# A change to a kernel

A Trainium2 kernel in Tile for eight cores. Each change is traced through the code before it is run; then its result is given, and at the end why.

## The inputs

From the reference program:

~~~python
D_MODEL = 1024
BATCH = 1
SEQ = 512
DEPTH = 2
GRID_W = 64
N_MEM = 256
HEAD_DIM = 64
NA_HEADS = 6
NA_KH = 8
NA_KW = 16
DIL_PAIRS = ((128, 1), (512, 4), (2048, 16))
DIL_HEADS_PER_GROUP = 2
DIL_HEADS = 6
MEM_HEADS = 4
D_A = 384
D_B = 384
D_B_OUT = 128
D_M = 256
N_BRANCH = 3
D_IN = 3 * D_A + 3 * D_B + D_M + N_BRANCH * D_MODEL
D_FF = 2816
CONV_W = 3
Q_BLOCK = 128
RMS_EPS = 1e-6
NEG_INF = -1e30
kernel_name = 'hybrid_na_dilated_mem_encoder'
_drawn_inputs = setup_float32
def setup_float32(seed: int = 0) -> dict:
    key = jax.random.key(0)
    ks = jax.random.split(key, 20)
    f32 = jnp.float32
    def nrm(k, shape, scale):
        return jax.random.normal(k, shape, f32) * scale
    def gain(k, shape):
        return 1.0 + 0.05 * jax.random.normal(k, shape, f32)
    return {
        'x': nrm(ks[0], (BATCH, SEQ, D_MODEL), 1.0),
        'mem': nrm(ks[1], (BATCH, N_MEM, D_MODEL), 1.0),
        'mem_norm_g': gain(ks[2], (D_MODEL,)),
        'g_pre_mix': gain(ks[3], (DEPTH, D_MODEL)),
        'w_in': nrm(ks[4], (DEPTH, D_MODEL, D_IN), D_MODEL ** -0.5),
        'rpb_na': nrm(ks[5], (DEPTH, NA_HEADS, 2 * NA_KH - 1, 2 * NA_KW - 1), 0.5),
        'w_mem_kv': nrm(ks[6], (DEPTH, D_MODEL, 2 * D_M), D_MODEL ** -0.5),
        'b_gate': nrm(ks[7], (DEPTH, N_BRANCH, D_MODEL), 0.1),
        'w_br_a': nrm(ks[8], (DEPTH, D_A, D_MODEL), D_A ** -0.5),
        'w_br_b': nrm(ks[9], (DEPTH, D_B_OUT, D_MODEL), D_B_OUT ** -0.5),
        'w_br_m': nrm(ks[10], (DEPTH, D_M, D_MODEL), D_M ** -0.5),
        'w_out': nrm(ks[11], (DEPTH, D_MODEL, D_MODEL), D_MODEL ** -0.5),
        'g_post_mix': gain(ks[12], (DEPTH, D_MODEL)),
        'g_pre_ffn': gain(ks[13], (DEPTH, D_MODEL)),
        'w_up': nrm(ks[14], (DEPTH, D_MODEL, 2 * D_FF), D_MODEL ** -0.5),
        'conv_w': nrm(ks[15], (DEPTH, CONV_W, 2 * D_FF), CONV_W ** -0.5),
        'conv_b': nrm(ks[16], (DEPTH, 2 * D_FF), 0.02),
        'w_down': nrm(ks[17], (DEPTH, D_FF, D_MODEL), D_FF ** -0.5),
        'g_post_ffn': gain(ks[18], (DEPTH, D_MODEL)),
    }
def setup_float32(seed=0):
    import zlib
    import numpy as np
    out = dict(_drawn_inputs(seed))
    spreads = {}
    factors = {}
    for name, (base, spread) in spreads.items():
        noise = np.random.default_rng([zlib.crc32(name.encode()), seed]).standard_normal(out[name].shape)
        drawn = base * np.exp(spread * noise) if base else spread * noise
        out[name] = __import__('jax').numpy.asarray(drawn.astype(out[name].dtype))
    for name, factor in factors.items():
        out[name] = (out[name] * factor).astype(out[name].dtype)
    return out
def setup_inputs():
    return {k: jnp.asarray(v).astype(jnp.bfloat16) for k, v in setup_float32(0).items()}
~~~

## The kernel

This version passes the check below. Parts that the changes do not touch are left out, as marked.

~~~python
import ml_dtypes
import numpy as np
import concourse.bass as bass
from concourse import mybir
BF = mybir.dt.bfloat16
F32 = mybir.dt.float32
ACTF = mybir.ActivationFunctionType
ALU = mybir.AluOpType
D = 1024
S = 512
EPS = 1e-6
NEG = -1e30
FF = 2816
FC = 352
GROUPS = [list(range(8))]
LNEXP = "natural_log_exp_and_others"
EXPTANH = "exp_and_others"
GELU = "gelu_apprx_tanh_and_others"
def input_shard_spec():
    return {"x": (None, ("core_a", "core_b", "hbm"), None)}
def _tables():
    p = np.arange(128)
# ... lines 23 to 28 left out
    mask = np.zeros((8, 128, 15, 64), np.float32)
# ... lines 30 to 35 left out
    pc = np.zeros((8, 128, 8), np.float32)
# ... lines 37 to 47 left out
def kernel(tc, ins, outs):
# ... lines 49 to 51 left out
    pc_d = nc.inline_tensor(pc_np, name="pctab")
# ... lines 53 to 55 left out
    with ExitStack() as es:
        wp = es.enter_context(tc.sbuf_pool(name="wp", bufs=1))
        cp = es.enter_context(tc.sbuf_pool(name="cp", bufs=1))
# ... lines 59 to 62 left out
        dp = es.enter_context(tc.tile_pool(name="dp", bufs=1, space=bass.MemoryType.DRAM))
        pm = es.enter_context(tc.psum_pool(name="pm", bufs=4))
        pt = es.enter_context(tc.psum_pool(name="pt", bufs=2))
        pv = es.enter_context(tc.psum_pool(name="pv", bufs=1))
        pg = es.enter_context(tc.psum_pool(name="pg", bufs=1))
        def ptile(pool):
            return pool.tile([128, 512], F32, name={id(pm): "pmt", id(pt): "ptp", id(pv): "pvt", id(pg): "pgt"}[id(pool)])
        def ttile():
            return ptile(pt)[:].bitcast(BF)
        acts, tables = [], []
        def behind(ins, before, why):
            tc.add_manual_dep(ins.ins, before.ins.name, mybir.DependencyInfo(mybir.DependencyClass.NoSync, mybir.DependencyReason.DATA), reason=why)
        loads = []
        def ld(out, in_):
            d = nc.sync.dma_start(out=out, in_=in_)
            if loads:
                behind(d, loads[-1], "load order")
            loads.append(d)
            return d
        def act(*args, **kw):
            a = nc.scalar.activation(*args, **kw)
            if tables:
                behind(a, tables[-1], "table")
            acts.append(a)
            return a
        def table(name):
            t = nc.scalar.preload_act_table_set(name)
            for a in acts:
                behind(t, a, "table")
            if tables and not acts:
                behind(t, tables[-1], "table")
            acts.clear()
            tables.append(t)
        v3 = lambda t: t.rearrange("p (k t) -> p k t", t=64)
        table(LNEXP)
        x_sb = cp.tile([64, D], BF, name="x_sb")
        ld(x_sb[:], ins["x"][0, :, :])
        idb = cp.tile([128, 128], BF, name="idb")
        nc.scalar.dma_start(out=idb[:], in_=id_d[:, :])
        mem_sb = cp.tile([128, 2, D], BF, name="mem_sb")
        ld(mem_sb[:], ins["mem"][0, :, :].rearrange("(a p) d -> p a d", p=128))
        vec0 = cp.tile([24, 128], BF, name="vec0")
        nc.scalar.dma_start(out=vec0[0:16, :], in_=ins["g_pre_mix"][:, :].rearrange("l (k c) -> (l k) c", c=128))
        nc.scalar.dma_start(out=vec0[16:24, :], in_=ins["mem_norm_g"][:].rearrange("(k c) -> k c", c=128))
        vec1 = cp.tile([128, 128], BF, name="vec1")
        nc.gpsimd.memset(vec1[:], 0.0)
        vrows = {"g_post_mix": 0, "g_pre_ffn": 16, "g_post_ffn": 32}
        pid = nc.sync.partition_id()
# ... lines 111 to 113 left out
        L = 64 + 930 * 2 + 64
        zb = cp.tile([64, 64], BF, name="zb")
        nc.gpsimd.memset(zb[:], 0.0)
        scr = dp.tile([64, L], BF, name="scr")
        h0 = (pid % 3) * 2
        def load_rpb(l):
            src = ins["rpb_na"][l, bass.ds(h0, 2), :, :].rearrange("h a b -> (h a b)").unsqueeze(0).to_broadcast([64, 930])
            ld(scr[:, 64 + 930 * l:64 + 930 * (l + 1)], src)
            if l == 1:
                ld(scr[:, L - 64:L], zb[:])
            else:
                ld(scr[:, 0:64], zb[:])
                ld(scr[:, 994:1058], zb[:])
        wqkv, wg, wup, wbr, wout, wmkv, wdn = {}, {}, {}, {}, {}, {}, {}
        def load_qkv(l, after=None):
            t = wp.tile([128, 3, 8, 128], BF, name="wqkv")
            if after is not None:
                after(t[0:1, 0, 0, 0:1])
            for i in range(3):
                if l == 0 and i == 2:
                    break
                ld(t[:, i, :, :], ins["w_in"][l, :, bass.ds(qcol + i * 384, 128)].rearrange("(k p) c -> p k c", p=128))
            wqkv[l] = t
        def load_gates(l):
            t = wp.tile([128, 8, 384], BF, name="wg")
            ld(t[:], ins["w_in"][l, :, bass.ds(pid * 384 + 2560, 384)].rearrange("(k p) c -> p k c", p=128))
            wg[l] = t
        def load_mid(l, after):
            t = wp.tile([128, 6, D], BF, name="wbr")
            after(t[0:1, 0, 0:1])
            ld(t[:, 0:3, :], ins["w_br_a"][l, :, :].rearrange("(k p) c -> p k c", p=128))
            ld(t[:, 3, :], ins["w_br_b"][l, :, :])
            ld(t[:, 4:6, :], ins["w_br_m"][l, :, :].rearrange("(k p) c -> p k c", p=128))
            wbr[l] = t
            t = wp.tile([128, 8, D], BF, name="wout")
            for j in range(4):
                ld(t[:, 2 * j:2 * j + 2, :], ins["w_out"][l, 256 * j:256 * j + 256, :].rearrange("(k p) c -> p k c", p=128))
            wout[l] = t
        def load_ffn(l, after):
            t = wp.tile([128, 2, 8, FC], BF, name="wup")
            after(t[0:1, 0, 0, 0:1])
            for half in range(2):
                ld(t[:, half, :, :], ins["w_up"][l, :, bass.ds(pid * FC + half * FF, FC)].rearrange("(k p) c -> p k c", p=128))
            wup[l] = t
            t = wp.tile([128, 3, D], BF, name="wdn")
            for j in range(3):
                n = 128 if j < 2 else 96
                ld(t[0:n, j, :], ins["w_down"][l, bass.ds(pid * FC + 128 * j, n), :])
            wdn[l] = t
        def load_mkv(l, after=None):
            t = wp.tile([128, 2, 8, 128], BF, name="wmkv")
            if after is not None:
                after(t[0:1, 0, 0, 0:1])
            for i in range(2):
                ld(t[:, i, :, :], ins["w_mem_kv"][l, :, bass.ds(last * 128 + i * 256, 128)].rearrange("(k p) c -> p k c", p=128))
            wmkv[l] = t
# ... lines 170 to 172 left out
        rp = cp.tile([128, 2, 15, 64], BF, name="rp")
        nc.gpsimd.memset(rp[:], 0.0)
        def load_rp(l):
            for h in range(2):
                off = 64 + 930 * l + 465 * h + 15
                for a in range(2):
                    skew = bass.AP(tensor=base.tensor, offset=base.offset + off, ap=[[L - 1, 64], [31, 15 - a], [1, 64]])
                    ld(rp[64 * a:64 * a + 64, h, a:15, :], skew)
        eps = cp.tile([128, 1], F32, name="eps")
        nc.vector.memset(eps[:], EPS)
        ones = cp.tile([128, 128], BF, name="ones")
        nc.vector.memset(ones[:], 1.0)
        vi = wp.tile([128, 960], mybir.dt.int32, name="wup")
        nc.gpsimd.iota(vi[:], [[1, 960]], base=-448, channel_multiplier=-1)
        def gexpand(ncols, rows, name, src):
            t = cp.tile([128, ncols, 64], BF, name=name)
            nc.vector.tensor_copy(t[:], src[:, rows:rows + ncols].unsqueeze(2).to_broadcast([128, ncols, 64]))
            return t
        gps = ttile()
        nc.tensor.transpose(gps[:, 0:24], vec0[:], idb[0:24, 0:24])
        mgv = cp.tile([128, 8], F32, name="mgv")
# ... lines 194 to 196 left out
        g1 = cp.tile([128, 8], F32, name="g1")
        nc.vector.tensor_copy(g1[:], gps[:, 8:16])
        gx["g_pre_mix", 1] = cp.tile([128, 8, 64], BF, name="gpm1")
        nc.gpsimd.tensor_copy(gx["g_pre_mix", 1][:], g1[:].unsqueeze(2).to_broadcast([128, 8, 64]))
        KC = 4
        def warm(n, rhs, late=None):
            ps = ptile(pt)
            for _ in range(n):
                m = nc.tensor.matmul(ps[:, 0:rhs.shape[1]], lhsT=idb[:], rhs=rhs, start=True, stop=True, skip_group_check=True)
                if late is not None:
                    behind(m, late, "idle work")
        def gather(make_h, nwarm=30):
            ev, hs = [], []
            for c in range(2):
                h = a2.tile([128, KC * 64], BF, name="h")
                make_h(c, h)
                hs.append(h)
                ev.append(ap.tile([128, KC, 512], BF, name=f"ev{c}"))
            with tc.collective(replica_groups=GROUPS, shared_outs=[e[:] for e in ev], sems=2) as cc:
                incs = [cc.remote_dma_broadcast_einops(ev[c][:], v3(hs[c][:]), remote_sem=cc.sems[c], repeat="R p k t -> S p k (R t)") for c in range(2)]
                for c in range(2):
                    cc.wait_inc(cc.sems[c], incs[c], acquire=[ev[c][:]])
            def after(region):
                behind(nc.gpsimd.tensor_copy(region, hs[1][0:1, 0:1]), cc.triggers[-1], "load window")
            warm(nwarm, hs[0][:, 0:128])
            return (lambda k: ev[k // KC][:, k % KC, :]), after
        sx = cp.tile([64, 1], F32, name="sx")
        junk = cp.tile([64, D], BF, name="junk")
        act(junk[:], x_sb[:], ACTF.Square, accum_out=sx[:])
        act(sx[:], sx[:], ACTF.Ln, bias=eps[0:64, :], scale=1.0 / D)
        xexp = act(sx[:], sx[:], ACTF.Exp, scale=-0.5)
        xs = cp.tile([64, D], BF, name="xs")
        nc.vector.tensor_scalar(xs[:], x_sb[:], sx[:], None, op0=ALU.mult)
        xps = ttile()
        for k in range(8):
            nc.tensor.transpose(xps[:, k * 64:(k + 1) * 64], xs[:, k * 128:(k + 1) * 128], idb[0:64, 0:64])
        def h_first(c, h):
            nc.vector.tensor_tensor(v3(h[:]), v3(xps[:, c * 256:(c + 1) * 256]), gx["g_pre_mix", 0][:, c * KC:(c + 1) * KC, :], op=ALU.mult)
        hx, after = gather(h_first, 12)
        mask = cp.tile([128, 960], BF, name="mask")
        after(mask[0:1, 0:1])
        ld(mask[:], mask_d[bass.ds(pid * 128, 128), :])
        pc = cp.tile([128, 8], F32, name="pc")
        ld(pc[:], pc_d[bass.ds(pid * 128, 128), :])
        load_rp(0)
        load_mkv(0)
        ld(wqkv[0][:, 2, :, :], ins["w_in"][0, :, bass.ds(qcol + 768, 128)].rearrange("(k p) c -> p k c", p=128))
        load_gates(0)
        emb = cp.tile([8, 256], BF, name="emb")
        ld(emb[:], em_d[:, :])
        memT = cp.tile([128, 8, 256], BF, name="memT")
        mn = wp.tile([128, 2, D], BF, name="wout")
        ms = cp.tile([128, 2], F32, name="ms")
        for a in range(2):
            mj = wp.tile([128, D], BF, name="wbr")
            behind(act(mj[:], mem_sb[:, a, :], ACTF.Square, accum_out=ms[:, a:a + 1]), xexp, "x first")
        act(ms[:], ms[:], ACTF.Ln, bias=eps[:], scale=1.0 / D)
        mexp = act(ms[:], ms[:], ACTF.Exp, scale=-0.5)
        issued = [mexp]
        def lda(out, in_):
            d = nc.scalar.dma_start(out=out, in_=in_)
            behind(d, issued[-1], "after the memory's norm")
            issued.append(d)
        pida = nc.scalar.partition_id()
        for nm in ("g_post_mix", "g_pre_ffn", "g_post_ffn"):
            lda(out=vec1[vrows[nm]:vrows[nm] + 16, :], in_=ins[nm][:, :].rearrange("l (k c) -> (l k) c", c=128))
        for l in range(2):
            lda(out=vec1[72 + 3 * l:75 + 3 * l, :], in_=ins["b_gate"][l, :, :].rearrange("b d -> (b d)")[bass.ds(pida * 384, 384)].rearrange("(k c) -> k c", c=128))
        cw = ins["conv_w"][:, :, :].rearrange("l t (h c) -> (l t h) c", h=2)
        cb = ins["conv_b"][:, :].rearrange("l (h c) -> (l h) c", h=2)
        for k in range(3):
            n = 128 if k < 2 else 96
            lda(out=vec1[78 + 12 * k:90 + 12 * k, 0:n], in_=cw[:, bass.ds(pida * FC + 128 * k, n)])
            lda(out=vec1[114 + 4 * k:118 + 4 * k, 0:n], in_=cb[:, bass.ds(pida * FC + 128 * k, n)])
        for a in range(2):
            nc.vector.tensor_scalar(mn[:, a, :], mem_sb[:, a, :], ms[:, a:a + 1], None, op0=ALU.mult)
            mp = ttile()
            for k in range(8):
                nc.tensor.transpose(mp[:, k * 128:(k + 1) * 128], mn[:, a, k * 128:(k + 1) * 128], idb[:])
            nc.vector.tensor_tensor(memT[:, :, a * 128:(a + 1) * 128], mp[:].rearrange("p (k t) -> p k t", t=128),
                                    mgv[:].unsqueeze(2).to_broadcast([128, 8, 128]), op=ALU.mult)
        xT = cp.tile([128, 512], F32, name="xT")
# ... lines 279 to 282 left out
        xg = ap.tile([128, 512], BF, name="xg")
        twos = cp.tile([128, 128], BF, name="twos")
        nc.vector.memset(twos[:], 2.0)
        kTm, vm = {}, {}
        def mem_kv(l, late):
            kTm[l] = cp.tile([128, 2, 256], BF, name="kTm")
# ... lines 289 to 293 left out
            vm[l] = cp.tile([128, 2, 256], BF, name="vm")
# ... lines 295 to 300 left out
        bias = cp.tile([128, 2, 960], F32, name="bias")
        alb = cp.tile([128, 2, 960], F32, name="alb")
        dist = wp.tile([128, 960], F32, name="wdn")
        nc.vector.scalar_tensor_tensor(dist[:], vi[:], -1.0, vi[:], op0=ALU.mult, op1=ALU.max)
        def make_bias(l):
            for h in range(2):
                if l == 0:
                    nc.vector.scalar_tensor_tensor(alb[:, h, :], dist[:], pc[:, 2 + h:3 + h], mask[:], op0=ALU.mult, op1=ALU.add)
                nc.vector.scalar_tensor_tensor(bias[:, h, :], rp[:, h, :, :].rearrange("p a b -> p (a b)"), pc[:, 4:5], alb[:, h, :], op0=ALU.mult, op1=ALU.add)
        make_bias(0)
        def bc(t, n):
            return t[:].unsqueeze(1).to_broadcast([128, n, 64])
        slast = [None]
        def col_sum(pool, lhsT, blocks):
            ss = ptile(pool)
            parts = [(q, i) for q in blocks for i in range(q.shape[1] // 64)]
            for n, (q, i) in enumerate(parts):
                slast[0] = nc.tensor.matmul(ss[:, 0:64], lhsT=lhsT[:], rhs=q[:, i * 64:(i + 1) * 64], start=(n == 0), stop=(n == len(parts) - 1))
            return ss[:, 0:64]
        def rstd(ss):
            ln = a2.tile([128, 64], F32, name="ln")
            act(ln[:], ss, ACTF.Ln, bias=eps[:], scale=1.0 / D)
            rs = a2.tile([128, 64], F32, name="rs")
            act(rs[:], ln[:], ACTF.Exp, scale=-0.5)
            return rs
        flat = lambda t: t[:].rearrange("p k t -> p (k t)")
        def norms(ys, post, pre, cpool):
            w = 512 // len(ys)
            yg = ap.tile([128, 512], BF, name="yg")
            u = ap.tile([128, 512], BF, name="u")
            sq1, sq2, xy = [], [], []
            for c, y in enumerate(ys):
                s = slice(c * w, (c + 1) * w)
                sq = ap.tile([128, w], BF, name=f"sq{w}_{c}")
# ... lines 335 to 337 left out
                sq = ap.tile([128, w], BF, name=f"sg{w}_{c}")
                act(sq[:], yg[:, s], ACTF.Square)
                sq2.append(sq)
                q = ap.tile([128, w], BF, name=f"xy{w}_{c}")
                (nc.vector if c == len(ys) - 1 else nc.gpsimd).tensor_tensor(q[:], xT[:, s], yg[:, s], op=ALU.mult)
                xy.append(q)
            rs = rstd(col_sum(pv, ones, sq1))
            sc, sb = col_sum(cpool, ones, sq2), col_sum(pg, twos, xy)
            warm(16, yg[:, 384:512], slast[0])
            for c in range(2):
                s = slice(c * 256, (c + 1) * 256)
                nc.vector.tensor_tensor(u[:, s], yg[:, s], flat(gx[pre])[:, s], op=ALU.mult)
            ss = a2.tile([128, 64], F32, name="sxx")
            p1 = a2.tile([128, 64], F32, name="p1")
            half = [slice(c * 256, (c + 1) * 256) for c in range(2)]
            ops = [nc.vector.tensor_tensor(v3(u[:, s]), v3(u[:, s]), bc(rs, 4), op=ALU.mult) for s in half]
            ops.append(nc.vector.tensor_tensor(p1[:], sc, rs[:], op=ALU.mult))
            ops.append(nc.vector.tensor_tensor(p1[:], p1[:], sb, op=ALU.add))
            ops.append(nc.vector.tensor_tensor(p1[:], p1[:], rs[:], op=ALU.mult))
            ops.append(nc.vector.tensor_tensor(ss[:], p1[:], sxx[0][:], op=ALU.add))
            ops.append(nc.vector.tensor_scalar(ss[:], ss[:], 0.0, None, op0=ALU.max))
            sxx[0] = ss
            rs2 = rstd(ss[:])
            ops += [nc.vector.tensor_tensor(u[:, s], u[:, s], xg[:, s], op=ALU.add) for s in half]
            for a, b in zip(ops, ops[1:]):
                behind(b, a, "the sums between")
            make_h = lambda c, h: nc.vector.tensor_tensor(v3(h[:]), v3(u[:, c * 256:(c + 1) * 256]), bc(rs2, 4), op=ALU.mult)
            def update(nxt):
                t = ap.tile([128, 512], BF, name="t")
                nc.gpsimd.tensor_tensor(v3(t[:]), v3(yg[:]), bc(rs, 8), op=ALU.mult)
                nc.gpsimd.tensor_tensor(xT[:], xT[:], t[:], op=ALU.add)
                if nxt is not None:
                    nc.gpsimd.tensor_tensor(xg[:], xT[:], flat(gx[nxt]), op=ALU.mult)
            return make_h, update
        def last_norm(ys, post, out):
            w = 512 // len(ys)
            yg = ap.tile([128, 512], BF, name="yg")
            sqs = []
            for c, y in enumerate(ys):
                s = slice(c * w, (c + 1) * w)
                sq = ap.tile([128, w], BF, name=f"sq{w}_{c}")
# ... lines 379 to 382 left out
            t = ap.tile([128, 512], BF, name="t")
# ... lines 384 to 387 left out
        vec = cp.tile([128, 128], F32, name="vec")
        hb = cp.tile([128, 6], F32, name="hb")
        sxx = []
        def set_up(late):
            vps = ttile()
            behind(nc.tensor.transpose(vps[:, 0:128], vec1[:], idb[:]), late, "after the projections")
            nc.vector.tensor_copy(vec[:], vps[:, 0:128])
            nc.vector.tensor_scalar(hb[:], vec[:, 72:78], 0.5, None, op0=ALU.mult)
            load_rpb(1)
            load_mid(0, lambda r: nc.gpsimd.tensor_copy(r, vec[0:1, 0:1]))
            for nm in ("g_post_mix", "g_pre_ffn", "g_post_ffn"):
                for l in range(2):
                    gx[nm, l] = cp.tile([128, 8, 64], BF, name=f"{nm}{l}")
                    nc.gpsimd.tensor_copy(gx[nm, l][:], vec[:, vrows[nm] + 8 * l:vrows[nm] + 8 * l + 8].unsqueeze(2).to_broadcast([128, 8, 64]))
            nc.gpsimd.tensor_tensor(xg[:], xT[:], flat(gx["g_pre_ffn", 0]), op=ALU.mult)
            sqx = ap.tile([128, 512], BF, name="yg")
            act(sqx[:], xT[:], ACTF.Square)
            sx0 = a2.tile([128, 64], F32, name="sxx")
            nc.vector.tensor_copy(sx0[:], col_sum(pv, ones, [sqx]))
            sxx.append(sx0)
        for l in range(2):
            if l == 1:
                hx, after = gather(make_h)
                update(("g_pre_ffn", 1))
                load_mid(1, after)
            table(EXPTANH)
            ps_q, ps_k, ps_v = ptile(pm), ptile(pm), ptile(pm)
            for c in range(2):
                for i, ps in ((0, ps_q), (1, ps_k)):
                    for k in range(c * KC, (c + 1) * KC):
                        mlast = nc.tensor.matmul(ps[:], lhsT=wqkv[l][:, i, k, :], rhs=hx(k), start=(k == 0), stop=(k == 7))
# ... lines 419 to 421 left out
            qT = ap.tile([128, 512], BF, name="qT")
            act(qT[:], ps_q[:], ACTF.Copy, scale=0.125)
            kT = ap.tile([128, 512], BF, name="kT")
            nc.vector.scalar_tensor_tensor(kT[:], ps_k[:], pc[:, 0:1], kTm[l][:].rearrange("p a b -> p (a b)"), op0=ALU.mult, op1=ALU.add)
            order = {"pe": None, "dve": None}
            def queue(eng, ins_):
                if order[eng] is not None:
                    behind(ins_, order[eng], "attention order")
                order[eng] = ins_
            def pe(*args, **kw):
                queue("pe", nc.tensor.matmul(*args, **kw))
            def values(js):
                for j in js:
                    for k in range(8):
                        pe(ps_v[:, j * 128:(j + 1) * 128], lhsT=hx(k)[:, 128 * j:128 * j + 128], rhs=wqkv[l][:, 2, k, :], start=(k == 0), stop=(k == 7))
            negm = ap.tile([128, 4, 2], F32, name="negm")
            den = ap.tile([128, 4, 2], F32, name="den")
            rden = ap.tile([128, 4, 2], F32, name="rden")
            o_ps = ptile(pv)
            mds = ap.tile([8, 512], BF, name="mds")
            oT = ap.tile([128, 512], BF, name="oT")
            gs = ap.tile([128, 8, 3, 64], BF, name="gs")
            md = ap.tile([128, 4, 8], BF, name="md")
            S_, P_, T_ = {}, {}, {}
            def scores(t):
                for h in range(2):
                    hp = slice(64 * h, 64 * h + 64)
                    S_[t, h] = ptile(pm)
                    pe(S_[t, h][:], lhsT=qT[hp, t * 128:(t + 1) * 128], rhs=kT[hp, :], start=True, stop=True)
            def expo(t, h):
                sc = a3.tile([128, 512], F32, name="sc")
                b0 = (7 - 2 * t) * 64
                queue("dve", nc.vector.tensor_tensor_reduce(sc[:], S_[t, h][:], bias[:, h, b0:b0 + 512], scale=-1.0, scalar=3.0e38, op0=ALU.add, op1=ALU.min, accum_out=negm[:, t, h:h + 1]))
                P_[t, h] = a4.tile([128, 512], BF, name="pr")
                act(P_[t, h][:], sc[:], ACTF.Exp, bias=negm[:, t, h:h + 1], scale=-1.0, accum_out=den[:, t, h:h + 1])
            def share(t, h):
                pr = P_[t, h]
                queue("dve", nc.vector.reciprocal(rden[:, t, h:h + 1], den[:, t, h:h + 1]))
                queue("dve", nc.vector.tensor_scalar(pr[:], pr[:], rden[:, t, h:h + 1], None, op0=ALU.mult))
            def turn(t):
                for h in range(2):
                    T_[t, h] = ttile()
                    for k in range(4):
                        queue("pe", nc.tensor.transpose(T_[t, h][:, k * 128:(k + 1) * 128], P_[t, h][:, k * 128:(k + 1) * 128], idb[:]))
            def turned(t):
                for h in range(2):
                    pT = a4.tile([128, 512], BF, name="pT")
                    if h == 0:
                        queue("dve", nc.vector.tensor_copy(pT[:], T_[t, h][:, 0:512]))
                    else:
                        act(pT[:], T_[t, h][:, 0:512], ACTF.Copy)
                    T_[t, h] = pT
            def apply(t):
                for h in range(2):
                    hp = slice(64 * h, 64 * h + 64)
                    for k in range(4):
                        pe(o_ps[hp, t * 128:(t + 1) * 128], lhsT=vS[:, k, hp], rhs=T_[t, h][:, k * 128:(k + 1) * 128], start=(k == 0), stop=(k == 3), skip_group_check=True)
            def gate_products():
                for j in range(3):
                    ps = ptile(pg)
                    for k in range(8):
                        pe(ps[:], lhsT=wg[l][:, k, j * 128:(j + 1) * 128], rhs=hx(k), start=(k == 0), stop=(k == 7))
                        if k == 7:
                            ge = a2.tile([128, 512], F32, name="ge")
                            act(ge[:], ps[:], ACTF.Tanh, bias=hb[:, 3 * l + j:3 * l + j + 1], scale=0.5)
                            nc.gpsimd.tensor_scalar(gs[:, :, j, :], v3(ge[:]), 0.5, 0.5, op0=ALU.mult, op1=ALU.add)
                        yield
            products = gate_products()
            def gates(n):
                for _ in range(n):
                    next(products, None)
            def stats():
                for i, (src, sgn) in enumerate(((negm, -1.0), (den, 1.0))):
                    hi = md[:, :, 4 * i:4 * i + 2]
                    queue("dve", nc.vector.tensor_scalar(hi, src[:], sgn, None, op0=ALU.mult))
                    queue("dve", nc.vector.scalar_tensor_tensor(md[:, :, 4 * i + 2:4 * i + 4], src[:], sgn, hi, op0=ALU.mult, op1=ALU.subtract))
            values((0, 1))
# ... lines 499 to 503 left out
            vS = ap.tile([128, 4, 128], BF, name="vS")
            queue("dve", nc.vector.scalar_tensor_tensor(vS[:].rearrange("p a b -> p (a b)"), ps_v[:], pc[:, 0:1], vm[l][:].rearrange("p a b -> p (a b)"), op0=ALU.mult, op1=ALU.add))
            share(0, 1)
            gates(4)
            scores(1)
            expo(1, 0)
            expo(1, 1)
            share(1, 0)
            scores(2)
            gates(4)
            turn(0)
            turned(0)
            expo(2, 0)
            share(1, 1)
            scores(3)
            apply(0)
            expo(2, 1)
            share(2, 0)
            turn(1)
            turned(1)
            expo(3, 0)
            share(2, 1)
            gates(4)
            apply(1)
            expo(3, 1)
            share(3, 0)
            turn(2)
            turned(2)
            share(3, 1)
            stats()
            gates(4)
            apply(2)
            gr = ap.tile([128, 8, 3, 64], BF, name="gr")
            mr = ap.tile([8, 8, 64], BF, name="mr")
            orv = ap.tile([128, 8, 64], BF, name="orv")
            send = dict(rearrange="R p S f -> S p R f")
            with tc.collective(replica_groups=GROUPS, shared_outs=[gr[:], mr[:], orv[:]], sems=3) as cc:
                turn(3)
                turned(3)
                mp = ptile(pg)[:].bitcast(BF)
                for t in range(4):
                    queue("pe", nc.tensor.transpose(mp[0:8, t * 128:(t + 1) * 128], md[:, t, :], idb[:]))
                queue("dve", nc.vector.tensor_copy(mds[:], mp[0:8, 0:512]))
                i1 = cc.remote_dma_broadcast_einops(mr[:], mds[:].rearrange("p (s t) -> p s t", t=64), remote_sem=cc.sems[1], **send)
                queue("dve", nc.vector.tensor_copy(oT[:, 0:384], o_ps[:, 0:384]))
                apply(3)
                queue("dve", nc.vector.tensor_copy(oT[:, 384:512], o_ps[:, 384:512]))
                i2 = cc.remote_dma_broadcast_einops(orv[:], oT[:].rearrange("p (s t) -> p s t", t=64), remote_sem=cc.sems[2], **send)
                gates(4)
                cc.wait_inc(cc.sems[1], i1, acquire=[mr[:]])
                mdp = ptile(pt)
                for i in range(2):
                    pe(mdp[:, i * 192:(i + 1) * 192], lhsT=emb[:, i * 128:(i + 1) * 128], rhs=mr[:, 3:6, :], start=True, stop=True)
                gates(4)
                i0 = cc.remote_dma_broadcast_einops(gr[:].rearrange("p r j t -> p r (j t)"), gs[:].rearrange("p r j t -> p r (j t)"), remote_sem=cc.sems[0], **send)
                cc.wait_inc(cc.sems[2], i2, acquire=[orv[:]])
                cc.wait_inc(cc.sems[0], i0, acquire=[gr[:]])
            def after_o(region):
                behind(nc.gpsimd.tensor_copy(region, gs[0:1, 7, 2, 0:1]), cc.triggers[-1], "load window")
            load_ffn(l, after_o)
            mdv = ap.tile([128, 192], F32, name="mdv")
            nc.vector.tensor_copy(mdv[:], mdp[:, 0:192])
            mm = lambda g: mdv[:, 64 * g:64 * g + 64]
            mx = ap.tile([128, 64], F32, name="mx")
            nc.vector.tensor_tensor(mx[:], mm(0), mm(1), op=ALU.max)
            nc.vector.tensor_tensor(mx[:], mx[:], mm(2), op=ALU.max)
            ew = ap.tile([128, 3, 64], F32, name="ew")
            nc.vector.tensor_tensor(ew[:], v3(mdv[:]), bc(mx, 3), op=ALU.subtract)
            act(ew[:], ew[:], ACTF.Exp)
            table(LNEXP)
            nc.vector.tensor_tensor(ew[:], ew[:], v3(mdp[:, 192:384]), op=ALU.mult)
            sw = ap.tile([128, 64], F32, name="sw")
# ... lines 576 to 578 left out
            ob = ap.tile([128, 3, 64], F32, name="ob")
            nc.vector.tensor_tensor(ob[:], ew[:], orv[:, 3:6, :], op=ALU.mult)
            nc.vector.tensor_tensor(ob[:, 0, :], ob[:, 0, :], ob[:, 1, :], op=ALU.add)
            nc.vector.tensor_tensor(ob[:, 0, :], ob[:, 0, :], ob[:, 2, :], op=ALU.add)
            od = ap.tile([128, 64], BF, name="od")
            nc.vector.tensor_tensor(od[:], ob[:, 0, :], sw[:], op=ALU.mult)
            srcs = {0: [(k, orv[:, k, :]) for k in range(3)], 2: [(4, orv[:, 6, :]), (5, orv[:, 7, :])], 1: [(3, od[:])]}
            mg = ap.tile([128, 512], BF, name="mg")
            brp = {b: ptile(pm) for b in (0, 2, 1)}
            ms_ = {}
            def branch(b):
                for i, (kt, r) in enumerate(srcs[b]):
                    for n in range(8):
                        nc.tensor.matmul(brp[b][:, n * 64:(n + 1) * 64], lhsT=wbr[l][:, kt, n * 128:(n + 1) * 128], rhs=r,
                                         start=(i == 0 and n == 0), stop=(i == len(srcs[b]) - 1), skip_group_check=True)
            def gated(b, c):
                g = gr[:].rearrange("p r j t -> p (r j) t")[:, 8 * b + 4 * c:8 * b + 4 * c + 4, :]
                ms_[b, c] = ap.tile([128, 256], BF, name=f"m{b}{c}")
                nc.vector.tensor_tensor(v3(ms_[b, c][:]), v3(brp[b][:, c * 256:(c + 1) * 256]), g, op=ALU.mult)
            for b in (0, 2, 1):
                branch(b)
            for c in range(2):
                mc = mg[:, c * 256:(c + 1) * 256]
                gated(0, c)
                gated(2, c)
                nc.vector.tensor_tensor(mc, ms_[0, c][:], ms_[2, c][:], op=ALU.add)
                gated(1, c)
                nc.vector.tensor_tensor(mc, mc, ms_[1, c][:], op=ALU.add)
            ys = [ptile(pm), ptile(pt)]
            for ks, ns in ((range(4), range(8)), (range(4, 8), range(4)), (range(4, 8), range(4, 8))):
                for k in ks:
                    for n in ns:
                        nc.tensor.matmul(ys[n // 4][:, n % 4 * 64:(n % 4 + 1) * 64], lhsT=wout[l][:, k, n * 128:(n + 1) * 128], rhs=mg[:, k * 64:(k + 1) * 64],
                                         start=(k == 0 and n % 4 == 0), stop=(k == 7), skip_group_check=True)
            make_h, update = norms([y[:, 0:256] for y in ys], ("g_post_mix", l), ("g_pre_ffn", l), pm)
            hx, after = gather(make_h)
            update(("g_pre_mix", 1) if l == 0 else None)
            table(GELU)
            if l == 0:
# ... lines 618 to 624 left out
            for j in range(3):
                n = 128 if j < 2 else 96
                us = [a2.tile([128, 512], F32, name=f"u{half}") for half in range(2)]
                ga = a2.tile([128, 512], BF, name="ga")
                f = ap.tile([128, 512], BF, name=f"f{j}")
                for a0, b0 in ((0, 512),) if j < 2 else ((0, 256), (256, 512)):
# ... lines 631 to 635 left out
                    for half in range(2):
# ... lines 637 to 641 left out
                        nc.vector.scalar_tensor_tensor(u[0:n, lo:b0], ps[0:n, lo - 1 - a:b0 - 1 - a], vec[0:n, wc[0]:wc[0] + 1], u[0:n, lo:b0], op0=ALU.mult, op1=ALU.add)
                        nc.vector.scalar_tensor_tensor(u[0:n, a0:hi], ps[0:n, a0 + 1 - a:hi + 1 - a], vec[0:n, wc[2]:wc[2] + 1], u[0:n, a0:hi], op0=ALU.mult, op1=ALU.add)
                    act(ga[0:n, a0:b0], us[0][0:n, a0:b0], ACTF.Gelu_apprx_tanh)
                    nc.vector.tensor_tensor(f[0:n, a0:b0], ga[0:n, a0:b0], us[1][0:n, a0:b0], op=ALU.mult)
                fs.append(f)
            table(LNEXP)
            dps = [None] * 8
            dlast = [None]
            def down(m, js):
                for j in js:
                    n = 128 if j < 2 else 96
                    dlast[0] = nc.tensor.matmul(dps[m][:], lhsT=wdn[l][0:n, j, m * 128:(m + 1) * 128], rhs=fs[j][0:n, :], start=(j == 0), stop=(j == 2))
            for m, pool in enumerate((pt, pt, pv, pg, pm, pm)):
                dps[m] = ptile(pool)
                down(m, (0, 1))
            rv = [ap.tile([128, 8, 128], BF, name=f"rv{c}") for c in range(4)]
            pa = [ap.tile([128, 8, 2, 64], BF, name=f"pa{c}") for c in range(4)]
            with tc.collective(replica_groups=GROUPS, shared_outs=[r[:] for r in rv], sems=4) as cc:
                incs = []
                for m in range(8):
                    c, i = m // 2, m % 2
                    if m >= 6:
                        dps[m] = ptile(pm)
                        down(m, (0, 1))
                    down(m, (2,))
                    src = v3(dps[m][:])
                    if i == 0:
                        nc.vector.tensor_copy(pa[c][:, :, i, :], src)
                    else:
                        act(pa[c][:, :, i, :], src, ACTF.Copy)
                        incs.append(cc.remote_dma_broadcast_einops(rv[c][:], pa[c][:].rearrange("p s n t -> p s (n t)"), remote_sem=cc.sems[c], rearrange="R p S f -> S p R f"))
                for c in range(4):
                    cc.wait_inc(cc.sems[c], incs[c], acquire=[rv[c][:]])
            if l == 0:
                mem_kv(1, dlast[0])
            yb = []
            for c in range(4):
                ps = ptile(pm)
                for r in range(8):
                    nc.tensor.matmul(ps[:, 0:128], lhsT=idb[:], rhs=rv[c][:, r, :], start=(r == 0), stop=(r == 7))
                yb.append(ps[:, 0:128])
            if l == 0:
                make_h, update = norms(yb, ("g_post_ffn", 0), ("g_pre_mix", 1), pt)
            else:
                xo = ap.tile([128, 512], BF, name="xo")
                last_norm(yb, ("g_post_ffn", 1), xo)
        oall = [wp.tile([64, 8, 256], BF, name=nm) for nm in ("wout", "wbr", "wup", "wg")]
        ow = []
        for q in range(4):
# ... lines 691 to 693 left out
            o = ap.tile([64, 256], BF, name=f"ow{q}")
# ... lines 695 to 699 left out
        with tc.collective(replica_groups=GROUPS, shared_outs=[o[:] for o in oall], sems=4) as cc:
            incs = [cc.remote_dma_broadcast_einops(oall[q][:], ow[q][:], remote_sem=cc.sems[q], repeat="R p f -> S p R f") for q in range(4)]
            for q in range(4):
                cc.wait_inc(cc.sems[q], incs[q], acquire=[oall[q][:]])
        for q in range(4):
            ld(outs[0][0, :, q * 256:(q + 1) * 256].rearrange("(r t) d -> t r d", t=64), oall[q][:])
~~~

## The check

Each version is built for the chip and then run in the instruction-level simulator with its race detector on. The run must end, and the outputs must be finite and agree with the reference within bounds. A version can fail by a data race, a semaphore race, a deadlock, NaN or inf, wrong values, a read of memory that it has not written, or a refusal by the build. The simulator fills memory that was never written with NaN and refuses most reads of bytes that still belong to an earlier tile. Tile gives a tile its slot at its first write; tiles of one tag take their slots in the order in which the code first writes them, while other ready work may be reordered; a deadlock over slots is found when the kernel is built.

## Change 1, to the kernel above

~~~diff
--- before.py
+++ after.py
@@ -136,7 +136,8 @@
             wqkv[l] = t
         def load_gates(l):
             t = wp.tile([128, 8, 384], BF, name="wg")
-            ld(t[:], ins["w_in"][l, :, bass.ds(pid * 384 + 2560, 384)].rearrange("(k p) c -> p k c", p=128))
+            for j, b in enumerate((0, 2, 1)):
+                ld(t[:, :, j * 128:(j + 1) * 128], ins["w_in"][l, :, bass.ds(pid * 128 + 2560 + 1024 * b, 128)].rearrange("(k p) c -> p k c", p=128))
             wg[l] = t
         def load_mid(l, after):
             t = wp.tile([128, 6, D], BF, name="wbr")
@@ -205,7 +206,7 @@
                 m = nc.tensor.matmul(ps[:, 0:rhs.shape[1]], lhsT=idb[:], rhs=rhs, start=True, stop=True, skip_group_check=True)
                 if late is not None:
                     behind(m, late, "idle work")
-        def gather(make_h, nwarm=30):
+        def gather(make_h, nwarm=18):
             ev, hs = [], []
             for c in range(2):
                 h = a2.tile([128, KC * 64], BF, name="h")
@@ -233,13 +234,13 @@
         def h_first(c, h):
             nc.vector.tensor_tensor(v3(h[:]), v3(xps[:, c * 256:(c + 1) * 256]), gx["g_pre_mix", 0][:, c * KC:(c + 1) * KC, :], op=ALU.mult)
         hx, after = gather(h_first, 12)
+        pc = cp.tile([128, 8], F32, name="pc")
+        after(pc[0:1, 0:1])
+        ld(pc[:], pc_d[bass.ds(pid * 128, 128), :])
         mask = cp.tile([128, 960], BF, name="mask")
-        after(mask[0:1, 0:1])
         ld(mask[:], mask_d[bass.ds(pid * 128, 128), :])
-        pc = cp.tile([128, 8], F32, name="pc")
-        ld(pc[:], pc_d[bass.ds(pid * 128, 128), :])
+        load_mkv(0)
         load_rp(0)
-        load_mkv(0)
         ld(wqkv[0][:, 2, :, :], ins["w_in"][0, :, bass.ds(qcol + 768, 128)].rearrange("(k p) c -> p k c", p=128))
         load_gates(0)
         emb = cp.tile([8, 256], BF, name="emb")
@@ -261,7 +262,7 @@
         for nm in ("g_post_mix", "g_pre_ffn", "g_post_ffn"):
             lda(out=vec1[vrows[nm]:vrows[nm] + 16, :], in_=ins[nm][:, :].rearrange("l (k c) -> (l k) c", c=128))
         for l in range(2):
-            lda(out=vec1[72 + 3 * l:75 + 3 * l, :], in_=ins["b_gate"][l, :, :].rearrange("b d -> (b d)")[bass.ds(pida * 384, 384)].rearrange("(k c) -> k c", c=128))
+            lda(out=vec1[72 + 3 * l:75 + 3 * l, :], in_=ins["b_gate"][l, :, bass.ds(pida * 128, 128)])
         cw = ins["conv_w"][:, :, :].rearrange("l t (h c) -> (l t h) c", h=2)
         cb = ins["conv_b"][:, :].rearrange("l (h c) -> (l h) c", h=2)
         for k in range(3):
@@ -311,11 +312,13 @@
         def bc(t, n):
             return t[:].unsqueeze(1).to_broadcast([128, n, 64])
         slast = [None]
-        def col_sum(pool, lhsT, blocks):
+        def col_sum(pool, lhsT, blocks, late=None):
             ss = ptile(pool)
             parts = [(q, i) for q in blocks for i in range(q.shape[1] // 64)]
             for n, (q, i) in enumerate(parts):
                 slast[0] = nc.tensor.matmul(ss[:, 0:64], lhsT=lhsT[:], rhs=q[:, i * 64:(i + 1) * 64], start=(n == 0), stop=(n == len(parts) - 1))
+                if late is not None:
+                    behind(slast[0], late, "after the projections")
             return ss[:, 0:64]
         def rstd(ss):
             ln = a2.tile([128, 64], F32, name="ln")
@@ -350,7 +353,8 @@
             ss = a2.tile([128, 64], F32, name="sxx")
             p1 = a2.tile([128, 64], F32, name="p1")
             half = [slice(c * 256, (c + 1) * 256) for c in range(2)]
-            ops = [nc.vector.tensor_tensor(v3(u[:, s]), v3(u[:, s]), bc(rs, 4), op=ALU.mult) for s in half]
+            scaled = lambda s: nc.vector.tensor_tensor(v3(u[:, s]), v3(u[:, s]), bc(rs, 4), op=ALU.mult)
+            ops = [scaled(half[0])]
             ops.append(nc.vector.tensor_tensor(p1[:], sc, rs[:], op=ALU.mult))
             ops.append(nc.vector.tensor_tensor(p1[:], p1[:], sb, op=ALU.add))
             ops.append(nc.vector.tensor_tensor(p1[:], p1[:], rs[:], op=ALU.mult))
@@ -358,6 +362,7 @@
             ops.append(nc.vector.tensor_scalar(ss[:], ss[:], 0.0, None, op0=ALU.max))
             sxx[0] = ss
             rs2 = rstd(ss[:])
+            ops.append(scaled(half[1]))
             ops += [nc.vector.tensor_tensor(u[:, s], u[:, s], xg[:, s], op=ALU.add) for s in half]
             for a, b in zip(ops, ops[1:]):
                 behind(b, a, "the sums between")
@@ -403,7 +408,7 @@
             sqx = ap.tile([128, 512], BF, name="yg")
             act(sqx[:], xT[:], ACTF.Square)
             sx0 = a2.tile([128, 64], F32, name="sxx")
-            nc.vector.tensor_copy(sx0[:], col_sum(pv, ones, [sqx]))
+            nc.vector.tensor_copy(sx0[:], col_sum(pv, ones, [sqx], late))
             sxx.append(sx0)
         for l in range(2):
             if l == 1:
@@ -440,7 +445,8 @@
             o_ps = ptile(pv)
             mds = ap.tile([8, 512], BF, name="mds")
             oT = ap.tile([128, 512], BF, name="oT")
-            gs = ap.tile([128, 8, 3, 64], BF, name="gs")
+            gs = ap.tile([128, 8, 2, 64], BF, name="gs")
+            gs2 = ap.tile([128, 8, 64], BF, name="gs2")
             md = ap.tile([128, 4, 8], BF, name="md")
             S_, P_, T_ = {}, {}, {}
             def scores(t):
@@ -483,8 +489,8 @@
                         pe(ps[:], lhsT=wg[l][:, k, j * 128:(j + 1) * 128], rhs=hx(k), start=(k == 0), stop=(k == 7))
                         if k == 7:
                             ge = a2.tile([128, 512], F32, name="ge")
-                            act(ge[:], ps[:], ACTF.Tanh, bias=hb[:, 3 * l + j:3 * l + j + 1], scale=0.5)
-                            nc.gpsimd.tensor_scalar(gs[:, :, j, :], v3(ge[:]), 0.5, 0.5, op0=ALU.mult, op1=ALU.add)
+                            act(ge[:], ps[:], ACTF.Tanh, bias=hb[:, 3 * l + (0, 2, 1)[j]:3 * l + (0, 2, 1)[j] + 1], scale=0.5)
+                            nc.gpsimd.tensor_scalar(gs[:, :, j, :] if j < 2 else gs2[:], v3(ge[:]), 0.5, 0.5, op0=ALU.mult, op1=ALU.add)
                         yield
             products = gate_products()
             def gates(n):
@@ -504,13 +510,14 @@
             vS = ap.tile([128, 4, 128], BF, name="vS")
             queue("dve", nc.vector.scalar_tensor_tensor(vS[:].rearrange("p a b -> p (a b)"), ps_v[:], pc[:, 0:1], vm[l][:].rearrange("p a b -> p (a b)"), op0=ALU.mult, op1=ALU.add))
             share(0, 1)
-            gates(4)
+            slots = iter((0, 0, 0, 8, 8, 0) if l == 0 else (4, 4, 0, 4, 4, 0))
+            gates(next(slots))
             scores(1)
             expo(1, 0)
             expo(1, 1)
             share(1, 0)
             scores(2)
-            gates(4)
+            gates(next(slots))
             turn(0)
             turned(0)
             expo(2, 0)
@@ -519,11 +526,12 @@
             apply(0)
             expo(2, 1)
             share(2, 0)
+            gates(next(slots))
             turn(1)
             turned(1)
             expo(3, 0)
             share(2, 1)
-            gates(4)
+            gates(next(slots))
             apply(1)
             expo(3, 1)
             share(3, 0)
@@ -531,35 +539,38 @@
             turned(2)
             share(3, 1)
             stats()
-            gates(4)
+            gates(next(slots))
             apply(2)
-            gr = ap.tile([128, 8, 3, 64], BF, name="gr")
+            gr = ap.tile([128, 8, 2, 64], BF, name="gr")
+            gr2 = ap.tile([128, 8, 64], BF, name="gr2")
             mr = ap.tile([8, 8, 64], BF, name="mr")
             orv = ap.tile([128, 8, 64], BF, name="orv")
             send = dict(rearrange="R p S f -> S p R f")
-            with tc.collective(replica_groups=GROUPS, shared_outs=[gr[:], mr[:], orv[:]], sems=3) as cc:
+            with tc.collective(replica_groups=GROUPS, shared_outs=[gr[:], gr2[:], mr[:], orv[:]], sems=4) as cc:
+                i0 = cc.remote_dma_broadcast_einops(gr[:].rearrange("p r j t -> p r (j t)"), gs[:].rearrange("p r j t -> p r (j t)"), remote_sem=cc.sems[0], **send)
                 turn(3)
                 turned(3)
-                mp = ptile(pg)[:].bitcast(BF)
+                mp = ttile()
                 for t in range(4):
                     queue("pe", nc.tensor.transpose(mp[0:8, t * 128:(t + 1) * 128], md[:, t, :], idb[:]))
                 queue("dve", nc.vector.tensor_copy(mds[:], mp[0:8, 0:512]))
                 i1 = cc.remote_dma_broadcast_einops(mr[:], mds[:].rearrange("p (s t) -> p s t", t=64), remote_sem=cc.sems[1], **send)
                 queue("dve", nc.vector.tensor_copy(oT[:, 0:384], o_ps[:, 0:384]))
+                gates(next(slots))
                 apply(3)
                 queue("dve", nc.vector.tensor_copy(oT[:, 384:512], o_ps[:, 384:512]))
                 i2 = cc.remote_dma_broadcast_einops(orv[:], oT[:].rearrange("p (s t) -> p s t", t=64), remote_sem=cc.sems[2], **send)
-                gates(4)
                 cc.wait_inc(cc.sems[1], i1, acquire=[mr[:]])
                 mdp = ptile(pt)
                 for i in range(2):
                     pe(mdp[:, i * 192:(i + 1) * 192], lhsT=emb[:, i * 128:(i + 1) * 128], rhs=mr[:, 3:6, :], start=True, stop=True)
-                gates(4)
-                i0 = cc.remote_dma_broadcast_einops(gr[:].rearrange("p r j t -> p r (j t)"), gs[:].rearrange("p r j t -> p r (j t)"), remote_sem=cc.sems[0], **send)
+                gates(24)
+                i3 = cc.remote_dma_broadcast_einops(gr2[:], gs2[:], remote_sem=cc.sems[3], **send)
+                cc.wait_inc(cc.sems[0], i0, acquire=[gr[:]])
                 cc.wait_inc(cc.sems[2], i2, acquire=[orv[:]])
-                cc.wait_inc(cc.sems[0], i0, acquire=[gr[:]])
+                cc.wait_inc(cc.sems[3], i3, acquire=[gr2[:]])
             def after_o(region):
-                behind(nc.gpsimd.tensor_copy(region, gs[0:1, 7, 2, 0:1]), cc.triggers[-1], "load window")
+                behind(nc.gpsimd.tensor_copy(region, gs2[0:1, 7, 0:1]), cc.triggers[-1], "load window")
             load_ffn(l, after_o)
             mdv = ap.tile([128, 192], F32, name="mdv")
             nc.vector.tensor_copy(mdv[:], mdp[:, 0:192])
@@ -589,19 +600,24 @@
             def branch(b):
                 for i, (kt, r) in enumerate(srcs[b]):
                     for n in range(8):
-                        nc.tensor.matmul(brp[b][:, n * 64:(n + 1) * 64], lhsT=wbr[l][:, kt, n * 128:(n + 1) * 128], rhs=r,
+                        blast[0] = nc.tensor.matmul(brp[b][:, n * 64:(n + 1) * 64], lhsT=wbr[l][:, kt, n * 128:(n + 1) * 128], rhs=r,
                                          start=(i == 0 and n == 0), stop=(i == len(srcs[b]) - 1), skip_group_check=True)
             def gated(b, c):
-                g = gr[:].rearrange("p r j t -> p (r j) t")[:, 8 * b + 4 * c:8 * b + 4 * c + 4, :]
+                g = gr2[:, 4 * c:4 * c + 4, :] if b == 1 else gr[:, 4 * c:4 * c + 4, b // 2, :]
                 ms_[b, c] = ap.tile([128, 256], BF, name=f"m{b}{c}")
                 nc.vector.tensor_tensor(v3(ms_[b, c][:]), v3(brp[b][:, c * 256:(c + 1) * 256]), g, op=ALU.mult)
-            for b in (0, 2, 1):
-                branch(b)
+            blast = [None]
+            branch(0)
+            branch(2)
+            warm(24, orv[:, 0:2, :].rearrange("p r t -> p (r t)"), blast[0])
+            branch(1)
             for c in range(2):
                 mc = mg[:, c * 256:(c + 1) * 256]
                 gated(0, c)
                 gated(2, c)
                 nc.vector.tensor_tensor(mc, ms_[0, c][:], ms_[2, c][:], op=ALU.add)
+            for c in range(2):
+                mc = mg[:, c * 256:(c + 1) * 256]
                 gated(1, c)
                 nc.vector.tensor_tensor(mc, mc, ms_[1, c][:], op=ALU.add)
             ys = [ptile(pm), ptile(pt)]
@@ -650,26 +666,32 @@
             def down(m, js):
                 for j in js:
                     n = 128 if j < 2 else 96
-                    dlast[0] = nc.tensor.matmul(dps[m][:], lhsT=wdn[l][0:n, j, m * 128:(m + 1) * 128], rhs=fs[j][0:n, :], start=(j == 0), stop=(j == 2))
-            for m, pool in enumerate((pt, pt, pv, pg, pm, pm)):
-                dps[m] = ptile(pool)
-                down(m, (0, 1))
+                    d = nc.tensor.matmul(dps[m][:], lhsT=wdn[l][0:n, j, m * 128:(m + 1) * 128], rhs=fs[j][0:n, :], start=(j == 0), stop=(j == 2))
+                    if dlast[0] is not None:
+                        behind(d, dlast[0], "order of the parts")
+                    dlast[0] = d
             rv = [ap.tile([128, 8, 128], BF, name=f"rv{c}") for c in range(4)]
             pa = [ap.tile([128, 8, 2, 64], BF, name=f"pa{c}") for c in range(4)]
             with tc.collective(replica_groups=GROUPS, shared_outs=[r[:] for r in rv], sems=4) as cc:
                 incs = []
-                for m in range(8):
+                pools = (pt, pt, pv, pg, pm, pm, pm, pm)
+                def send_part(m):
+                    down(m, (2,))
                     c, i = m // 2, m % 2
-                    if m >= 6:
-                        dps[m] = ptile(pm)
-                        down(m, (0, 1))
-                    down(m, (2,))
                     src = v3(dps[m][:])
                     if i == 0:
                         nc.vector.tensor_copy(pa[c][:, :, i, :], src)
                     else:
                         act(pa[c][:, :, i, :], src, ACTF.Copy)
                         incs.append(cc.remote_dma_broadcast_einops(rv[c][:], pa[c][:].rearrange("p s n t -> p s (n t)"), remote_sem=cc.sems[c], rearrange="R p S f -> S p R f"))
+                for m in range(7):
+                    dps[m] = ptile(pools[m])
+                    down(m, (0, 1))
+                for m in range(8):
+                    send_part(m)
+                    if m == 1:
+                        dps[7] = ptile(pools[7])
+                        down(7, (0, 1))
                 for c in range(4):
                     cc.wait_inc(cc.sems[c], incs[c], acquire=[rv[c][:]])
             if l == 0:
~~~

### Trace

1. Hunks in order.
 - `load_gates`: three loads of 128 columns into tag `wg`.
 - `gather`: default `nwarm` 30 to 18.
 - `pc` is loaded first with the `after` marker; `mask` follows; `load_mkv(0)` precedes `load_rp(0)`.
 - `b_gate` rows 72+3l..74+3l of `vec1` come from a [3,128] slice.
 - `col_sum` gets `late`; `set_up` passes it.
 - `norms`: the second half's scaling moves behind `rstd`.
 - `gs`/`gr` are split into [128,8,2,64] and `gs2`/`gr2` [128,8,64]; the Tanh bias index is permuted.
 - Gate products follow `slots`; `mp` moves from `pg` to `pt`; the collective has four semaphores.
 - `gated` is reordered, with a `warm(24, ...)` on a `pt` bank.
 - Down projection: PE chain, seven tiles up front, the eighth after part 1.

2. Gate columns: does the new layout match its consumer? Core r loads `pid * 128 + 2560 + 1024 * b` for b = 0, 2, 1. Core 0 reads from 2560, 4608, 3584; core 7 reads from 3456, 5504, 4480. The largest end is 5632, which is D_IN = 1152+1152+256+3072. So position j holds branch (0,2,1)[j], and source core r holds chunk r of that branch. The consumer reads `gr[:, 4*c:4*c+4, b // 2, :]` for b = 0 (index 0) and b = 2 (index 1), and `gr2` for b = 1. Chunk n = r matches `brp[b][:, n * 64:(n + 1) * 64]`. Each operand is [128,4,64], as is `v3` of 256 columns.

3. Bias: row 72+3l+b holds branch b's 128 entries of this core. `hb` column 3l+b is used as `3 * l + (0, 2, 1)[j]`, so j = 1 takes branch 2. The [3,128] destination agrees with `ins["b_gate"][l, :, bass.ds(pida * 128, 128)]`.

4. Is `gs` complete when i0 is written? The generator yields once per k, 24 times, and the j store precedes the k = 7 yield. Layer 0: 0+0+0+8+8 = 16 before the collective; layer 1: 4+4+0+4+4 = 16. Thus j = 0 and 1 are both stored in code order before `i0`, and Tile tracks that read after write. The sixth slot is 0; there are five `next(slots)` before the collective and one in it, so the iterator suffices. `gates(24)` makes the last eight and then receives None. j = 2 goes to `gs2`, before i3. All of `gs2` is written by `v3(ge[:])`, [128,8,64]. GpSimd reads only SBUF `ge`, which suits the engine.

5. Can the collective hang? i1 depends on `md`, hence `stats`, on no j = 2 product. `mdp` waits for `mr`, which needs every core's i1; no i1 waits for `gates(24)` on any core. i2 needs `apply(3)`, placed before the wait. i3 needs j = 2, after the `mr` wait. Each increment i0..i3 has its own semaphore 0..3 and one wait naming it. The four receive regions are all in `shared_outs`, `gr2` included, and each is acquired before its later reader. The `after_o` marker reads `gs2[0:1, 7, 0:1]`, written by the j = 2 store, and lands in `wup`. No crossing of increments remains.

6. PSUM `pt`, two slots, around `mp`. `turn(3)` writes T(3,0) and T(3,1); `turned(3)` reads both (VectorE, ScalarE) before `mp` is written. `mp` takes whichever is freed; `mds` copies it out; `mdp` takes the next. The PE chain holds these in that order, and each release depends only on earlier PE work. `mp[0:8, 0:512]` as bf16 is 1 KiB of a bank, all four transposes covering 0..511. `pg` carries gate tiles j = 0, 1, 2; each Tanh releases the one bank. In layer 0 j = 1's first product waits for the Tanh of j = 0, which waits for nothing after it.

7. `warm(24, orv[:, 0:2, ...], blast[0])`: `orv` is read after its acquire, [128,128], and `idb` is [128,128]. `blast` is defined before the first call of `branch`, so the closure resolves. Its `pt` tile is first written while `mdp` may hold the other slot; `mp` was released by `mds`. Then `ys[1]` needs a slot: `mdp` ends at the `ew` product and the warm tile ends at its last matmul. Neither needs `ys`. The warm matmuls start and stop alone in their own bank, so they clear no bits of `brp`; the Trainium skill's PSUM page limits a clear to the bank written.

8. `gated` order: c = 0 and 1 first form m0 + m2, then both add m1. `ms_` tags are distinct per b and c, and `mg` halves are disjoint. The sums are the same.

9. `norms`: the chain is scaled(half 0), three on `p1`, two on `ss`, scaled(half 1), then two adds. Does a later op feed an earlier one? `rs2` needs `ss` only; scaled(half 1) needs `rs`; the adds need both scaled halves, already before them. `make_h` reads `u` afterwards. No cycle, and the in-place values are unchanged.

10. `set_up`'s `late`: the column-sum matmuls only gain an edge from an earlier PE instruction, as the transpose there already has. The call is in left-out lines; its argument already carries such an edge, so a cycle would need the projections to depend on `sx0`, which the printed lines do not show.

11. Loads: `after(pc[0:1, 0:1])` copies bf16 to fp32 on GpSimd, then the DMA overwrites all of `pc`, ordered by the tile's write-after-write. Every later `ld` is behind it. `load_mkv` and `load_rp` touch different tiles, and `load_rp(0)` still follows the scratch loads and precedes `load_rpb(1)`. `make_bias(0)` comes after both `pc` and `mask`.

12. Down projection, slots: m = 0,1 in `pt`, 2 in `pv`, 3 in `pg`, 4,5,6 in `pm`, and 7 takes the fourth `pm`. So all eight fit simultaneously. PE order by `dlast`: (0; 0,1) ... (6; 0,1), (0; 2), (1; 2), (7; 0,1), (2; 2) ... (7; 2). Could m = 4..6 starve the convolution tiles whose result `fs[2]` they await? Those tiles are written earlier in code, so they get their slots first under the tag order, and their release depends on VectorE and ScalarE, not on `dps`. The pools at lines 631-635 are left out; any of the four leaves that argument intact. Groups open at once lie in different banks, so no `start` clears another. `dps[7]` exists before `send_part(7)`. Part c is sent at m = 2c+1, after both halves of `pa[c]`, and `incs` has order 0..3. The layer-0 `mem_kv` and `yb` tiles wait for the copies, which come earlier.

13. Space: `gs`+`gs2` is 2048+1024 = 3072 bytes, the old size; `gr` likewise. No growth beyond padding. `nwarm` alters only idle work.

14. Weighing: no fault was found. The riskiest new access is the early i0 send of `gs`; it closes on the count of 16 products before the collective together with the store before each eighth `yield`. Second is the eight-bank down projection, closed by `pools` giving exactly four `pm` tiles. The forecast is a pass, with residual doubt in the left-out pools and the builder's scheduling.

Verdict before the run: it passes the check (chance of passing: 86 in 100).

### Result

The version passed the check.

## Why change 1 passed

A near version deadlocked:

~~~text
concourse.bass_interp.DeadlockException: Deadlock detected!
Tile pgt_607 (needed by I-608, InstMatmult from kernel.py::555) is waiting for a slot of tag 'pgt' (without tag= or offset=, a tile's tag is its name) of pool 'pg' (bufs=1); all of that tag's slots are held by pgt_573.
If the tiles on a line above must be live at the same time, raise bufs= for their tag or give some of them another tag.
Core 0, ins I-609, InstMatmult from kernel.py::555 deadlocked waiting for instruction I-608, InstMatmult from kernel.py::555 to start in instruction I-609
[cut]
~~~

From that version to this one:

~~~diff
--- before.py
+++ after.py
@@ -511,5 +511,5 @@
             queue("dve", nc.vector.scalar_tensor_tensor(vS[:].rearrange("p a b -> p (a b)"), ps_v[:], pc[:, 0:1], vm[l][:].rearrange("p a b -> p (a b)"), op0=ALU.mult, op1=ALU.add))
             share(0, 1)
-            slots = iter((0, 0, 0, 8, 4, 4) if l == 0 else (4, 4, 0, 4, 4, 0))
+            slots = iter((0, 0, 0, 8, 8, 0) if l == 0 else (4, 4, 0, 4, 4, 0))
             gates(next(slots))
             scores(1)
@@ -551,5 +551,5 @@
                 turn(3)
                 turned(3)
-                mp = ptile(pg)[:].bitcast(BF)
+                mp = ttile()
                 for t in range(4):
                     queue("pe", nc.tensor.transpose(mp[0:8, t * 128:(t + 1) * 128], md[:, t, :], idb[:]))
~~~

A unit of eight gate products fills one `ptile(pg)`, and only the Tanh of product k == 7 frees that single slot. So any other tile in `pg` that is first written in this PE chain must come at a multiple of eight products, and the send of `gs`, which holds j = 0 and 1, must come after sixteen. The near version's layer 0 made 0+0+0+8+4 = 12 before the collective and so left j = 1 half done. `mp = ptile(pg)...` then wanted the same slot. The remaining four products came later through `gates(next(slots))`, and `queue("pe", ...)` chains them behind the transposes into `mp`. The transposes wait for the slot, and the slot waits for products behind the transposes.

The message fits: `pgt_607`, needed by I-608 at the transpose line, waits for `pgt_573`, likely the j = 1 gate tile, with `bufs=1`. The rule is in the code and the message: one slot, and a PE chain that cannot be reordered.

The passing version removes it twice: 16 products come first in layer 0, and `mp = ttile()` leaves `pg`. Either would end this cycle (not run separately). The original kernel kept `mp` in `pg` but made 4+4+4+4 = 16 first. The count of 16 also has j = 0 and 1 stored before `i0` reads `gs`; `ttile()` alone would not give that (not run).

On a chip. No chip run of this version is shown, and a pass in the simulator leaves that open.

The trace in hindsight. The forecast was right. Step 4 decided it, with 16 products before the collective in either layer; step 6 put `mp` in `pt` and traced its slots. Neither said what an unfinished gate tile in `pg` would do to `mp`, which is the near version's fault. Steps 10 and 12 rested partly on left-out lines (the `set_up` call and the convolution's pool), and step 11's order after the scratch loads rests on a `load_rpb(0)` call not printed. The pass settles these doubts for the build and the simulator only.

To carry over. When work is spread over slots between queued instructions, add up the units done at each point where another tile takes a single-buffer PSUM tag or a send reads the result. Check that no group is left open there with its remainder queued behind that tile's first write.
